# A change to a kernel

A Trainium2 kernel in Tile. Each change is traced through the code before it is run; then its result is given, and at the end why.

## The inputs

From the reference program:

~~~python
D_MODEL = 1024
BATCH = 1
SEQ = 2048
DEPTH = 2
CHUNK = 64
N_META = 16
EPS = 1e-6
N_EVEN = (DEPTH + 1) // 2
N_ODD = DEPTH // 2
CONV_W = 4
LRU_WIDTH = D_MODEL
LRU_BLOCKS = 4
LRU_BLOCK = LRU_WIDTH // LRU_BLOCKS
RG_LRU_C = 8.0
SSD_WIDTH = D_MODEL
SSD_HEAD_DIM = 64
SSD_HEADS = SSD_WIDTH // SSD_HEAD_DIM
SSD_GROUPS = 2
SSD_HPG = SSD_HEADS // SSD_GROUPS
SSD_STATE = 128
SSD_CHUNK = CHUNK
SSD_CONV_DIM = SSD_WIDTH + 2 * SSD_GROUPS * SSD_STATE
EVEN_SPLITS = (LRU_WIDTH, 2 * LRU_WIDTH, 2 * LRU_WIDTH + SSD_WIDTH,
               2 * LRU_WIDTH + SSD_WIDTH + SSD_CONV_DIM)
EVEN_IN = 2 * LRU_WIDTH + SSD_WIDTH + SSD_CONV_DIM + SSD_HEADS
EVEN_MIX = LRU_WIDTH + SSD_WIDTH
SB_HEADS = 16
SB_HEAD_DIM = D_MODEL // SB_HEADS
SB_WIDTH = SB_HEADS * SB_HEAD_DIM
SB_BLOCK = 128
ODD_IN = 4 * SB_WIDTH
kernel_name = 'hybrid_rglru_ssd_stickbreaking_meta'
~~~

The reference program's inputs, by name, type and shape:

~~~text
x: float32 [1, 2048, 1024]
meta: float32 [16, 1024]
even_norm: float32 [1, 1024]
even_w_in: float32 [1, 1024, 4624]
lru_conv_w: float32 [1, 4, 1024]
lru_conv_b: float32 [1, 1024]
lru_w_a: float32 [1, 4, 256, 256]
lru_b_a: float32 [1, 1024]
lru_w_x: float32 [1, 4, 256, 256]
lru_b_x: float32 [1, 1024]
lru_lambda: float32 [1, 1024]
ssd_conv_w: float32 [1, 4, 1536]
ssd_conv_b: float32 [1, 1536]
ssd_dt_bias: float32 [1, 16]
ssd_a_log: float32 [1, 16]
ssd_d: float32 [1, 16]
ssd_norm: float32 [1, 1024]
even_w_out: float32 [1, 2048, 1024]
odd_norm: float32 [1, 1024]
odd_w_in: float32 [1, 1024, 4096]
odd_w_out: float32 [1, 1024, 1024]
final_norm: float32 [1024]
~~~

## The kernel

This version passes the check below. Parts that the changes do not touch are left out, as marked.

~~~python
from contextlib import ExitStack
import concourse.bass as bass
import concourse.tile as tile
from concourse import mybir
from concourse.masks import make_identity
from concourse._compat import with_exitstack
F32 = mybir.dt.float32
F32R = mybir.dt.float32r
F16 = mybir.dt.float16
I32 = mybir.dt.int32
AF = mybir.ActivationFunctionType
ALU = mybir.AluOpType
AX = mybir.AxisListType
PSUM = bass.MemoryType.PSUM
DRAM = bass.MemoryType.DRAM
P = 128
D = 1024
KT = 8
NM = 16
SEQ = 2048
L = NM + SEQ
EPS = 1e-6
HEADS = 16
EXP_MASK = 0x7F800000
TILES = [(0, NM)] + [(NM + P * i, P) for i in range(SEQ // P)]
NT = len(TILES)
CHUNKS = [(0, 412), (412, 412), (824, 412), (1236, 412), (1648, 416)]
CW = 416
@with_exitstack
def trunk_kernel(ctx: ExitStack, tc: tile.TileContext, a: dict, out: bass.AP, stop=None):
    nc = tc.nc
    V, S, G, T = nc.vector, nc.scalar, nc.gpsimd, nc.tensor
    def pool(name, bufs=1, side="left", space=None, stack=None):
        kw = dict(name=name, bufs=bufs, reuse_waits="tile")
        if space is not None:
            kw["space"] = space
        if side == "right":
            kw["side"] = "right"
        return (stack or ctx).enter_context(tc.tile_pool(**kw))
# ... lines 40 to 48 left out
    ya_d = dram.tile([2, P, KT, L], F16, name="ya_d")
    xbc_d = dram.tile([P, 12, L], F32, name="xbc_d")
    z_d = dram.tile([L, D], F32, name="z_d")
    ac_d = dram.tile([HEADS, NT, P], F32, name="ac_d")
    h1_d = dram.tile([L, D], F32, name="h1_d")
    o_d = dram.tile([P, KT, SEQ], F32, name="o_d")
    ident = const.tile([P, P], F32, name="ident")
    make_identity(nc, ident)
    ones = const.tile([P, P], F32, name="ones")
    V.memset(ones, 1.0)
    tri = const.tile([P, P], F32, name="tri")
    G.affine_select(out=tri, in_=ones, pattern=[[1, P]], compare_op=ALU.is_ge,
                    fill=0.0, base=0, channel_multiplier=-1)
    nhalf = const.tile([P, 1], F32, name="nhalf")
    V.memset(nhalf, -0.5)
    uh = slab.tile([P, KT, L], F16, name="uh")
    ul = slab.tile([P, KT, L], F16, name="ul")
    def rows(t):
        t0, n = TILES[t]
        return meta if t == 0 else x[0, t0 - NM:t0 - NM + n, :]
    def pow2_floor(dst, src):
        V.tensor_scalar(out=dst, in0=src, scalar1=1e-30, scalar2=None, op0=ALU.max)
        V.tensor_scalar(out=dst.bitcast(I32), in0=dst.bitcast(I32), scalar1=EXP_MASK,
                        scalar2=None, op0=ALU.bitwise_and)
    def rstd_of(ss, n, width, k=1.0):
        r = small.tile([P, 1], F32, name="rstd")
        V.tensor_scalar(out=r[:n], in0=ss[:n], scalar1=1.0 / (width * k * k),
                        scalar2=EPS / (k * k), op0=ALU.mult, op1=ALU.add)
        G.tensor_tensor(out=r[:n], in0=r[:n], in1=nhalf[:n], op=ALU.pow)
        return r
    def scaled_gain(p, src, name):
        row = p.tile([P, D], F32, name=name)
        nc.sync.dma_start(out=row, in_=src.rearrange("(o n) -> o n", o=1).to_broadcast([P, D]))
        m = small.tile([P, 1], F32, name="gm")
        V.tensor_reduce(out=m, in_=row, op=ALU.max, axis=AX.X, apply_absolute_value=True)
        p2 = small.tile([P, 1], F32, name="gp")
        pow2_floor(p2, m)
        r = small.tile([P, 1], F32, name="gr")
        V.reciprocal(out=r, in_=p2)
        V.tensor_scalar(out=row, in0=row, scalar1=r, scalar2=512.0, op0=ALU.mult, op1=ALU.mult)
        inv = const.tile([P, 1], F32, name=name + "_inv")
        V.tensor_scalar(out=inv, in0=p2, scalar1=1.0 / 512.0, scalar2=None, op0=ALU.mult)
        return row, inv
    class WPrep:
        def __init__(self, wp, ps_pool, inv_u, width, groups):
            self.wp, self.ps, self.inv_u, self.width = wp, ps_pool, inv_u, width
            self.groups, self.raws, self.ready = groups, {}, {}
        def load(self, i):
            if i >= len(self.groups):
                return
            src = self.groups[i]
            n = src.shape[1]
            raw = self.wp.tile([P, KT, self.width], F32, name="wraw", bufs=2)
            nc.sync.dma_start(out=raw[:, :, :n], in_=src.rearrange("(k p) c -> p k c", p=P))
            self.raws[i] = raw, n
        def scale(self, i):
            if i >= len(self.groups):
                return
            raw, n = self.raws[i]
            m = small.tile([P, 1], F32, name="wm")
            V.tensor_reduce(out=m, in_=raw[:, :, :n], op=ALU.max, axis=AX.XY, apply_absolute_value=True)
            ps = self.ps.tile([P, 1], F32, name="wps", tag="misc")
            T.matmul(ps, ones, m, start=True, stop=True)
            p2 = small.tile([P, 1], F32, name="wp2")
            pow2_floor(p2, ps)
            s = small.tile([P, 1], F32, name="ws")
            V.reciprocal(out=s, in_=p2)
            V.tensor_scalar(out=s, in0=s, scalar1=16384.0, scalar2=None, op0=ALU.mult)
            c = small.tile([P, 1], F32, name="wc", bufs=4)
# ... lines 118 to 120 left out
        def split(self, i):
            if i >= len(self.groups):
                return
            raw, n = self.raws.pop(i)
            s, c = self.ready[i]
            hi = self.wp.tile([P, KT, self.width], F16, name="whi", bufs=2)
            lo = self.wp.tile([P, KT, self.width], F16, name="wlo", bufs=2)
            S.activation(out=hi[:, :, :n], in_=raw[:, :, :n], func=AF.Copy, scale=s)
            V.scalar_tensor_tensor(out=lo[:, :, :n], in0=raw[:, :, :n], scalar=s, in1=hi[:, :, :n],
                                   op0=ALU.mult, op1=ALU.subtract)
            self.ready[i] = hi, lo, c
        def take(self, i):
            return self.ready.pop(i)
    def mm3(ps, lhs, rhs, nk, start=True, stop=True):
        lh, ll = lhs
        rh, rl = rhs
        for k in range(nk):
            T.matmul(ps, lh(k), rh(k), start=start and k == 0, stop=False)
            T.matmul(ps, lh(k), rl(k), start=False, stop=False)
            T.matmul(ps, ll(k), rh(k), start=False, stop=stop and k == nk - 1)
    def softplus(p, xin, dst, n, rows_=P):
        shape = list(xin.shape)
        t = [p.tile([P] + shape[1:], F32, name=f"sp{n}{i}") for i in range(3)]
        e, s2, q = [v[:rows_] for v in t]
        V.scalar_tensor_tensor(out=e, in0=xin, scalar=-1.0, in1=xin, op0=ALU.mult, op1=ALU.max)
        S.activation(out=e, in_=e, func=AF.Exp, scale=-1.0)
        V.tensor_scalar(out=q, in0=e, scalar1=2.0, scalar2=None, op0=ALU.add)
        V.reciprocal(out=q, in_=q)
        V.tensor_tensor(out=e, in0=e, in1=q, op=ALU.mult)
        V.tensor_tensor(out=s2, in0=e, in1=e, op=ALU.mult)
        V.tensor_scalar(out=q, in0=s2, scalar1=1.0 / 17, scalar2=None, op0=ALU.mult)
        for d in (15, 13, 11, 9, 7, 5, 3):
            V.scalar_tensor_tensor(out=q, in0=q, scalar=1.0 / d, in1=s2, op0=ALU.add, op1=ALU.mult)
        V.scalar_tensor_tensor(out=q, in0=q, scalar=1.0, in1=e, op0=ALU.add, op1=ALU.mult)
        V.tensor_scalar(out=e, in0=xin, scalar1=0.0, scalar2=None, op0=ALU.max)
        V.scalar_tensor_tensor(out=dst, in0=q, scalar=2.0, in1=e, op0=ALU.mult, op1=ALU.add)
    prm = const.tile([P, KT, 9], F32, name="prm")
    scv = const.tile([P, 12, 5], F32, name="scv")
    nsp = const.tile([P, KT], F32, name="nsp")
    psp = const.tile([P, KT], F32, name="psp")
    ysc = const.tile([P, 2 * KT], F32, name="ysc")
    def split_transposed(src, n, hi, lo, k0, c0, ps_pool):
        tr = ps_pool.tile([P, 4, P], F32, name="tr", bufs=2)
        for k in range(4):
            T.transpose(tr[:, k, :n], src[:n, k * P:(k + 1) * P], ident[:n, :n])
        S.activation(out=hi[:, k0:k0 + 4, c0:c0 + n], in_=tr[:, :, :n], func=AF.Copy)
        V.tensor_tensor(out=lo[:, k0:k0 + 4, c0:c0 + n], in0=tr[:, :, :n],
                        in1=hi[:, k0:k0 + 4, c0:c0 + n], op=ALU.subtract)
    def normalise(src, n, grow, junk):
        ss = small.tile([P, 1], F32, name="ss")
        S.activation(out=junk[:n], in_=src[:n], func=AF.Square, accum_out=ss[:n])
        r = rstd_of(ss, n, D)
        V.scalar_tensor_tensor(out=src[:n], in0=src[:n], scalar=r[:n], in1=grow[:n],
                               op0=ALU.mult, op1=ALU.mult)
    groups = []
    for j in range(4):
        groups.append(w_in0[:, 256 * j:256 * j + 256])
        groups.append(w_in0[:, 1024 + 256 * j:1280 + 256 * j])
    groups.append(w_in0[:, 4608:4624])
    for j in range(6):
        groups.append(w_in0[:, 3072 + 256 * j:3328 + 256 * j])
    for j in range(4):
        groups.append(w_in0[:, 2048 + 256 * j:2304 + 256 * j])
    sA = ctx.enter_context(ExitStack())
    wp = pool("wp", stack=sA)
    psA = pool("psA", bufs=1, space=PSUM, stack=sA)
    with ExitStack() as s0:
# ... lines 188 to 190 left out
        prep = WPrep(wp, psA, inv0, 256, groups)
        prep_load, prep_scale, prep_split = prep.load, prep.scale, prep.split
        ready = prep.ready
        for t in range(NT):
            t0, n = TILES[t]
            xt = p0.tile([P, D], F32, name="xt", bufs=4)
# ... lines 197 to 202 left out
            jk = p0.tile([P, D], F16, name="jk", bufs=2)
# ... lines 204 to 207 left out
        pr = p01.tile([9, D], F32, name="pr")
# ... lines 209 to 212 left out
        pq = p01.tile([5, 1536], F32, name="pq")
        nc.sync.dma_start(out=pq[0:4], in_=a["ssd_conv_w"][0])
        nc.sync.dma_start(out=pq[4:5], in_=a["ssd_conv_b"])
        tp = psA.tile([P, KT, 9], F32, name="tp", tag="misc")
        for k in range(KT):
            T.transpose(tp[:, k, :], pr[:, k * P:(k + 1) * P], ident[:9, :9])
        V.tensor_copy(out=prm, in_=tp)
        tq = psA.tile([P, 12, 5], F32, name="tq", tag="misc")
        for k in range(12):
            T.transpose(tq[:, k, :], pq[:, k * P:(k + 1) * P], ident[:5, :5])
        V.tensor_copy(out=scv, in_=tq)
        nl = p01.tile([P, KT], F32, name="nl")
        V.tensor_scalar(out=nl, in0=prm[:, :, 7], scalar1=-1.0, scalar2=None, op0=ALU.mult)
        softplus(p01, nl, psp, "a")
        V.tensor_scalar(out=nsp, in0=psp, scalar1=-8.0, scalar2=None, op0=ALU.mult)
        V.tensor_scalar(out=psp, in0=psp, scalar1=8.0, scalar2=None, op0=ALU.mult)
    bg = []
    def step(n=1):
        for _ in range(n):
            if bg:
                bg.pop(0)()
    def feature_chunk(hi, lo, h, c0, n):
        ps = psA.tile([P, CW], F32, name="acc", bufs=4)
        mm3(ps[:, :n],
            (lambda k: hi[:, k, h * P:(h + 1) * P], lambda k: lo[:, k, h * P:(h + 1) * P]),
            (lambda k: uh[:, k, c0:c0 + n], lambda k: ul[:, k, c0:c0 + n]), KT)
        return ps
    def conv_block(p, ps, c0, n, cvec, wv, bv, wlast, xprev, dst, defer):
        xin = p.tile([P, 3 + CW], F32, name="xin", bufs=3)
        S.activation(out=xin[:, 3:3 + n], in_=ps[:, :n], func=AF.Copy, scale=cvec)
# ... lines 243 to 247 left out
        S.activation(out=dst[:, c0:c0 + n], in_=ps[:, :n], func=AF.Identity, scale=wlast, bias=bv)
# ... lines 249 to 253 left out
    with ExitStack() as sl:
        lr = pool("lr", bufs=1, side="right", stack=sl)
        for j in range(4):
            hi, lo, c = ready.pop(gi)
            lx = []
            for h in range(2):
                kt = 2 * j + h
                wl = small.tile([P, 1], F32, name="wl")
                V.tensor_scalar(out=wl, in0=prm[:, kt, 3:4], scalar1=c, scalar2=None, op0=ALU.mult)
                lxt = lr.tile([P, L], F32, name="lx", bufs=2)
# ... lines 264 to 278 left out
            for nm in ("lru_w_a", "lru_w_x"):
                graw = lr.tile([P, 2, 256], F32, name="graw", bufs=1)
                nc.sync.dma_start(out=graw, in_=a[nm][0, j].rearrange("(k p) c -> p k c", p=P))
                gh = lr.tile([P, 2, 256], F32R, name="gh", bufs=2)
                gl = lr.tile([P, 2, 256], F32R, name="gl", bufs=2)
# ... lines 284 to 286 left out
            R = [lr.tile([P, L], F32, name="R", bufs=2) for _ in range(2)]
            I = [lr.tile([P, L], F32, name="I", bufs=2) for _ in range(2)]
            H = [lr.tile([P, L], F32, name="H", bufs=2) for _ in range(2)]
            for ci, (c0, n) in enumerate(CHUNKS):
                xh = lr.tile([P, 2, CW], F32R, name="xh", bufs=2)
                xl = lr.tile([P, 2, CW], F32R, name="xl", bufs=2)
# ... lines 293 to 296 left out
                for h in range(2):
                    kt = 2 * j + h
                    for w, dst, bi in ((gw[0], R, 5), (gw[1], I, 6)):
                        ps = psA.tile([P, CW], F32, name="acc", bufs=4)
# ... lines 301 to 307 left out
            def chain(h, kt, R, I, H):
                q = lr.tile([P, L // 2], F32, name="q", bufs=1)
# ... lines 310 to 329 left out
            for h in range(2):
                kt = 2 * j + h
                for ci, (c0, n) in enumerate(CHUNKS):
                    ps = feature_chunk(hi, lo, h, c0, n)
                    sg = lr.tile([P, CW], F32, name="sg", bufs=2)
# ... lines 335 to 340 left out
                m = small.tile([P, 1], F32, name="ym")
                V.tensor_reduce(out=m, in_=H[h], op=ALU.max, axis=AX.X, apply_absolute_value=True)
                p2 = small.tile([P, 1], F32, name="yp")
                pow2_floor(p2, m)
                s = small.tile([P, 1], F32, name="ysx")
# ... lines 346 to 355 left out
    V.tensor_scalar(out=ysc[:, KT:], in0=prm[:, :, 8], scalar1=1.0 / 1024.0, scalar2=None, op0=ALU.mult)
    sB = ctx.enter_context(ExitStack())
    dtp = pool("dtp", side="right", stack=sB)
    da = dtp.tile([P, NT, HEADS], F32, name="da")
    dtt = dtp.tile([P, NT, HEADS], F32, name="dtt")
    act = dtp.tile([P, NT, HEADS], F32, name="act")
    eac = dtp.tile([P, NT, HEADS], F32, name="eac")
    ela = dtp.tile([P, NT, HEADS], F32, name="ela")
    dst_ = dtp.tile([P, NT, HEADS], F32, name="dst_")
    dsk = dtp.tile([P, HEADS], F32, name="dsk")
# ... lines 366 to 370 left out
    dps = psA.tile([P, NT, HEADS], F32, name="dps", tag="misc")
# ... lines 372 to 376 left out
    with ExitStack() as sd:
        pd = pool("pd", side="right", stack=sd)
        db = pd.tile([P, HEADS], F32, name="db")
        al = pd.tile([P, HEADS], F32, name="al")
        for dst, nm in ((db, "ssd_dt_bias"), (al, "ssd_a_log"), (dsk, "ssd_d")):
            nc.sync.dma_start(out=dst, in_=a[nm].to_broadcast([P, HEADS]))
        S.activation(out=al, in_=al, func=AF.Exp)
        V.tensor_scalar(out=al, in0=al, scalar1=-1.0, scalar2=None, op0=ALU.mult)
        V.memset(dtt[:, 0, :], 0.0)
        V.memset(da[:, 0, :], 0.0)
        for r0, ts_ in ((NM, slice(0, 1)), (P, slice(1, NT))):
            nn = ts_.stop - ts_.start
            xx = pd.tile([P, nn, HEADS], F32, name="xx%d" % nn)[:r0]
# ... lines 390 to 396 left out
        cps = psA.tile([P, NT * HEADS], F32, name="cps", tag="misc")
        T.matmul(cps, tri, daf, start=True, stop=True)
        lps = psA.tile([P, NT * HEADS], F32, name="lps", tag="misc")
        T.matmul(lps, ones, daf, start=True, stop=True)
        actf = act.rearrange("p t h -> p (t h)")
        V.tensor_copy(out=actf, in_=cps)
        S.activation(out=eac.rearrange("p t h -> p (t h)"), in_=actf, func=AF.Exp)
        S.activation(out=ela.rearrange("p t h -> p (t h)"), in_=lps, func=AF.Exp)
        dsf = dst_.rearrange("p t h -> p (t h)")
        V.tensor_tensor(out=dsf, in0=lps, in1=actf, op=ALU.subtract)
        S.activation(out=dsf, in_=dsf, func=AF.Exp)
        V.tensor_tensor(out=dsf, in0=dsf, in1=dtt.rearrange("p t h -> p (t h)"), op=ALU.mult)
        for q in range(0, NT, 4):
            m = min(4, NT - q)
            aps = psA.tile([HEADS, 4, P], F32, name="aps", tag="misc")
            for i in range(m):
                T.matmul(aps[:, i, :], da[:, q + i, :], tri, start=True, stop=True)
            asb = pd.tile([HEADS, 4, P], F32, name="asb")
# ... lines 415 to 417 left out
    with ExitStack() as sx:
        xb = pool("xb", bufs=1, stack=sx)
        for j in range(6):
            hi, lo, c = ready.pop(gi)
            for h in range(2):
                b = 2 * j + h
                wl = small.tile([P, 1], F32, name="wl")
                V.tensor_scalar(out=wl, in0=scv[:, b, 3:4], scalar1=c, scalar2=None, op0=ALU.mult)
                cv = xb.tile([P, L], F32, name="cv", bufs=2)
# ... lines 427 to 437 left out
        woh = wo.tile([P, 16, D], F16, name="woh")
        wol = wo.tile([P, 16, D], F16, name="wol")
        wmx = small.tile([P, 16], F32, name="wmx")
        def wo_pass1(k):
            wr = xb.tile([P, D], F32, name="wr", bufs=3)
            nc.sync.dma_start(out=wr, in_=w_out0[k * P:(k + 1) * P, :])
            V.tensor_scalar(out=wr, in0=wr, scalar1=ysc[:, k:k + 1], scalar2=None, op0=ALU.mult)
            V.tensor_reduce(out=wmx[:, k:k + 1], in_=wr, op=ALU.max, axis=AX.X, apply_absolute_value=True)
        wst = const.tile([P, 16], F32, name="wst")
        woc = const.tile([P, 1], F32, name="woc")
        def wo_scale():
            m = small.tile([P, 1], F32, name="wm")
            V.tensor_reduce(out=m, in_=wmx, op=ALU.max, axis=AX.X)
            ps = psA.tile([P, 1], F32, name="wps", tag="misc")
            T.matmul(ps, ones, m, start=True, stop=True)
            p2 = small.tile([P, 1], F32, name="wp2")
            pow2_floor(p2, ps)
            s = small.tile([P, 1], F32, name="ws")
            V.reciprocal(out=s, in_=p2)
            V.tensor_scalar(out=wst, in0=ysc, scalar1=s, scalar2=16384.0, op0=ALU.mult, op1=ALU.mult)
            V.tensor_scalar(out=woc, in0=p2, scalar1=1.0 / 16384.0, scalar2=None, op0=ALU.mult)
        def wo_pass2(k):
            wr = xb.tile([P, D], F32, name="wr", bufs=3)
            nc.sync.dma_start(out=wr, in_=w_out0[k * P:(k + 1) * P, :])
            S.activation(out=woh[:, k, :], in_=wr, func=AF.Copy, scale=wst[:, k:k + 1])
            V.scalar_tensor_tensor(out=wol[:, k, :], in0=wr, scalar=wst[:, k:k + 1], in1=woh[:, k, :],
                                   op0=ALU.mult, op1=ALU.subtract)
# ... lines 465 to 467 left out
        for j in range(4):
            hi, lo, c = ready.pop(gi)
            for t in range(NT):
                t0, n = TILES[t]
                ps = psA.tile([P, CW], F32, name="acc", bufs=4)
# ... lines 473 to 475 left out
                zt = xb.tile([P, 256], F32, name="zt", bufs=3)
# ... lines 477 to 487 left out
    with ExitStack() as sb:
# ... lines 489 to 493 left out
        for g in range(2):
            st = pb1.tile([P, 512], F32, name="st%d" % g)
            V.memset(st, 0.0)
            stt.append(st)
        def bc(ap, n, m):
            return ap[:n].unsqueeze(2).to_broadcast([n, m, 64])
        def v3(ap):
            return ap.rearrange("p (h d) -> p h d", d=64)
        B = {}
        def loads_a(t):
            t0, n = TILES[t]
            b = B[t] = {}
            b["xs"] = pb.tile([P, 12, P], F32, name="xs", bufs=2)
            nc.sync.dma_start(out=b["xs"][:, :, :n], in_=xbc_d[:, :, t0:t0 + n])
            b["acr"] = []
            for g in range(4):
                acr = pb.tile([P, 4, P], F32, name="acr", bufs=5)
                nc.sync.dma_start(out=acr[:n, :, :n],
                                  in_=ac_d[4 * g:4 * g + 4, t, :n].unsqueeze(0).to_broadcast([n, 4, n]))
                b["acr"].append(acr)
        def load_z(t):
            t0, n = TILES[t]
            b = B[t]
            b["sz"] = pb.tile([P, D], F32, name="sz", bufs=1)
            nc.sync.dma_start(out=b["sz"][:n], in_=z_d[t0:t0 + n, :])
        def load_y(t):
            t0, n = TILES[t]
            b = B[t]
            b["ya"] = pb.tile([P, 2, KT, P], F16, name="ya", bufs=1)
            nc.sync.dma_start(out=b["ya"][:, 0, :, :n], in_=ya_d[0, :, :, t0:t0 + n])
            nc.sync.dma_start(out=b["ya"][:, 1, :, :n], in_=ya_d[1, :, :, t0:t0 + n])
        def load_h(t):
            t0, n = TILES[t]
            b = B[t]
            b["h"] = pb.tile([P, D], F32, name="h", bufs=1)
            nc.sync.dma_start(out=b["h"][:n], in_=rows(t))
        def s1(t):
# ... lines 531 to 533 left out
            gps = qb.tile([P, 2, P], F32, name="gps", tag="gb")
            for g in range(2):
                T.matmul(gps[:n, g, :n], xs[:, 8 + g, :n], xs[:, 10 + g, :n], start=True, stop=True)
            gm = pb1.tile([P, 2, P], F32, name="gmk")
            V.tensor_tensor(out=gm[:n, :, :n], in0=gps[:n, :, :n],
                            in1=tri[:n, :n].unsqueeze(1).to_broadcast([n, 2, n]), op=ALU.mult)
            bps = qb.tile([P, 2, P], F32, name="bps", tag="gb")
            for g in range(2):
                T.transpose(bps[:n, g, :], xs[:, 8 + g, :n], ident)
            bt = b["bt"] = pb1.tile([P, 2, P], F32, name="bt")
            S.activation(out=bt[:n], in_=bps[:n], func=AF.Copy)
            X = b["X"] = pb1.tile([P, D], F32, name="X")
            for k0 in (0, 4):
                xps = qb.tile([P, 512], F32, name="tr", bufs=2)
                for k in range(4):
                    T.transpose(xps[:n, k * P:(k + 1) * P], xs[:, k0 + k, :n], ident)
                S.activation(out=X[:n, k0 * P:k0 * P + 512], in_=xps[:n], func=AF.Copy)
            xd = b["xd"] = pb1.tile([P, D], F32, name="xd")
            xe = b["xe"] = pb1.tile([P, D], F32, name="xe")
# ... lines 553 to 555 left out
            for g in range(4):
                acr = b["acr"][g]
                for e in range(4):
                    hh = 4 * g + e
                    V.tensor_scalar(out=acr[:n, e, :n], in0=acr[:n, e, :n], scalar1=act[:n, t, hh:hh + 1],
                                    scalar2=0.0, op0=ALU.subtract, op1=ALU.min)
                S.activation(out=acr[:n, :, :n], in_=acr[:n, :, :n], func=AF.Exp)
                V.tensor_tensor(out=acr[:n, :, :n], in0=acr[:n, :, :n],
                                in1=gm[:n, g // 2, :n].unsqueeze(1).to_broadcast([n, 4, n]), op=ALU.mult)
            b["y"] = pb1.tile([P, D], F32, name="y")
        def s2(t, g):
            t0, n = TILES[t]
            b = B[t]
            gs = slice(512 * g, 512 * g + 512)
            hs = slice(8 * g, 8 * g + 8)
            st = stt[g]
            yo = qb.tile([P, 512], F32, name="sac", bufs=3)
            T.matmul(yo[:n], b["xs"][:, 10 + g, :n], st, start=True, stop=True)
            yd = qb.tile([P, 512], F32, name="sac", bufs=3)
            for e in range(8):
                T.matmul(yd[:n, 64 * e:64 * e + 64], b["acr"][2 * g + e // 4][:n, e % 4, :n],
                         b["xd"][:n, 512 * g + 64 * e:512 * g + 64 * e + 64], start=True, stop=True)
            dsp = qb.tile([P, 512], F32, name="sac", bufs=3)
            T.matmul(dsp, b["bt"][:n, g, :], b["xe"][:n, gs], start=True, stop=True)
            y = b["y"][:n, gs]
            G.tensor_tensor(out=v3(st), in0=v3(st), in1=bc(ela[:, t, hs], P, 8), op=ALU.mult)
            V.tensor_tensor(out=v3(y), in0=v3(yo[:n]), in1=bc(eac[:, t, hs], n, 8), op=ALU.mult)
            V.tensor_tensor(out=y, in0=y, in1=yd[:n], op=ALU.add)
            V.tensor_tensor(out=st, in0=st, in1=dsp, op=ALU.add)
            V.tensor_tensor(out=y, in0=y, in1=b["X"][:n, gs], op=ALU.add)
            V.tensor_tensor(out=y, in0=y, in1=b["sz"][:n, gs], op=ALU.mult)
            ss = small.tile([P, 1], F32, name="ssb")
            S.activation(out=b["xd"][:n, gs], in_=y, func=AF.Square, accum_out=ss[:n])
            r = rstd_of(ss, n, 512, 1024.0)
            S.activation(out=y, in_=y, func=AF.Copy, scale=r[:n])
        def s3(t):
            t0, n = TILES[t]
            b = B[t]
            b["yb"] = pb1.tile([P, 2, KT, P], F16, name="yb")
            for k0 in (0, 4):
                split_transposed(b["y"][:, k0 * P:k0 * P + 512], n, b["yb"][:, 0], b["yb"][:, 1], k0, 0, qb)
        def o_part(t, part):
            t0, n = TILES[t]
            b = B[t]
            if part == 0:
                b["ops"] = [qb.tile([P, 512], F32, name="ops%d" % h) for h in range(2)]
            y = b["ya"] if part == 0 else b["yb"]
            for h in range(2):
                hs = slice(512 * h, 512 * h + 512)
                mm3(b["ops"][h][:n],
                    (lambda k: y[:, 0, k, :n], lambda k: y[:, 1, k, :n]),
                    (lambda k: woh[:, 8 * part + k, hs], lambda k: wol[:, 8 * part + k, hs]),
                    KT, start=part == 0, stop=part == 1)
        def o_done(t):
            t0, n = TILES[t]
            b = B[t]
            h1 = b["h"]
            for h in range(2):
                hs = slice(512 * h, 512 * h + 512)
                V.scalar_tensor_tensor(out=h1[:n, hs], in0=b["ops"][h][:n], scalar=woc[:n], in1=h1[:n, hs],
                                       op0=ALU.mult, op1=ALU.add)
            nc.sync.dma_start(out=h1_d[t0:t0 + n, :], in_=h1[:n])
            normalise(h1, n, g1row, pb1.tile([P, D], F16, name="jkb"))
        def u_part(t):
            t0, n = TILES[t]
            for k0 in (0, 4):
                split_transposed(B[t]["h"][:, k0 * P:k0 * P + 512], n, uh, ul, k0, t0, qb)
            del B[t]
        loads_a(0)
# ... lines 625 to 649 left out
    if stop == "B":
# ... lines 651 to 654 left out
        nc.sync.dma_start(out=a["dbg_ul"], in_=ul)
        return
    with ExitStack() as sc:
        wp1 = pool("wp1", stack=sc)
        pc = pool("pc", stack=sc)
        qc = pool("qc", space=PSUM, stack=sc)
        onehot = pc.tile([P, 528], F32, name="onehot")
        V.memset(onehot[:, 0:400], 0.0)
        V.tensor_copy(out=onehot[:, 400:528], in_=ident)
        zero = pc.tile([P, 1], F32, name="zero")
        V.memset(zero, 0.0)
        class PSWrap:
            def tile(self, shape, dt, name=None, tag=None):
                return qc.tile(shape, dt, name=name, tag="acc")
        groups = []
        for p in range(8):
            for i in (1, 2, 0, 3):
                groups.append(w_in1[:, D * i + P * p:D * i + P * p + P])
        prep = WPrep(wp1, PSWrap(), inv1, P, groups)
        DN = 2.0 ** -16
        pairs = {}
        done = {-1: 4}
        def split_ps(ps, shape, hname, lname, bufs=2):
            h = pc.tile([P] + shape, F16, name=hname, bufs=bufs)
            l = pc.tile([P] + shape, F16, name=lname, bufs=bufs)
            S.activation(out=h, in_=ps, func=AF.Copy, scale=DN)
            V.scalar_tensor_tensor(out=l, in0=ps, scalar=DN, in1=h, op0=ALU.mult, op1=ALU.subtract)
            return h, l
        def proj(p):
            yield lambda: p < 2 or done[p - 2] == 4
            d = pairs[p] = {"q": {}, "g": {}}
            gi = 4 * p
            if p == 0:
                prep.load(0)
                prep.load(1)
                prep.scale(0)
                prep.split(0)
            def ahead(i, stage):
                if stage == 0:
                    prep.load(i + 1)
                elif stage == 1:
                    prep.scale(i)
                else:
                    prep.split(i)
            d["k"] = kk = pc.tile([P, 2, L], F16, name="kk", bufs=2)
            def fchunk(hi, lo, c0, n, res):
                ps = qc.tile([P, 512], F32, name="acc")
                res.append(ps)
                for k0 in range(0, KT, 2):
                    mm3(ps[:, :n], (lambda k: hi[:, k0 + k, :], lambda k: lo[:, k0 + k, :]),
                        (lambda k: uh[:, k0 + k, c0:c0 + n], lambda k: ul[:, k0 + k, c0:c0 + n]), 2,
                        start=k0 == 0, stop=k0 == KT - 2)
                    yield
            hi, lo, ck = prep.take(gi)
            for ci, (c0, n) in enumerate(CHUNKS):
                res = []
                yield from fchunk(hi, lo, c0, n, res)
                h, l = split_ps(res[0][:, :n], [n], "sth", "stl")
                nc.sync.dma_start(out=kk[0:64, 0, c0:c0 + n], in_=h[0:64])
                nc.sync.dma_start(out=kk[64:P, 0, c0:c0 + n], in_=l[0:64])
                nc.sync.dma_start(out=kk[0:64, 1, c0:c0 + n], in_=l[64:P])
                nc.sync.dma_start(out=kk[64:P, 1, c0:c0 + n], in_=h[64:P])
                if ci < 3:
                    ahead(gi + 1, ci)
                yield
            hi, lo, cv = prep.take(gi + 1)
            d["v"] = vv = pc.tile([P, 2, NT, P], F16, name="vv", bufs=2)
            co = pc.tile([P, 1], F32, name="co", bufs=2)
            V.tensor_scalar(out=co, in0=cv, scalar1=2.0, scalar2=None, op0=ALU.mult)
            d["co"] = co
            for gix, tg in enumerate(([0], [1, 2, 3, 4], [5, 6, 7, 8], [9, 10, 11, 12], [13, 14, 15, 16])):
                ps = qc.tile([P, 4, P], F32, name="acc")
                for ti, t in enumerate(tg):
                    t0, n = TILES[t]
                    mm3(ps[:n, ti, :],
                        (lambda k: uh[:, k, t0:t0 + n], lambda k: ul[:, k, t0:t0 + n]),
                        (lambda k: hi[:, k, :], lambda k: lo[:, k, :]), KT)
                    yield
                vh, vl = vv[:n, 0, tg[0]:tg[-1] + 1, :], vv[:n, 1, tg[0]:tg[-1] + 1, :]
                S.activation(out=vh, in_=ps[:n, :len(tg), :], func=AF.Copy, scale=DN)
                V.scalar_tensor_tensor(out=vl, in0=ps[:n, :len(tg), :], scalar=DN, in1=vh,
                                       op0=ALU.mult, op1=ALU.subtract)
                if gix < 3:
                    ahead(gi + 2, gix)
                yield
            hi, lo, cq = prep.take(gi + 2)
            cz = pc.tile([P, 1], F32, name="cz", bufs=2)
            V.tensor_scalar(out=cz, in0=ck, scalar1=cq, scalar2=2.0 ** 29, op0=ALU.mult, op1=ALU.mult)
            ncz = pc.tile([P, 1], F32, name="ncz", bufs=2)
            V.tensor_scalar(out=ncz, in0=cz, scalar1=-1.0, scalar2=None, op0=ALU.mult)
            d["cz"], d["ncz"] = cz, ncz
            for ci in range(4):
                c0 = NM + 512 * ci
                yield lambda: done[p - 1] >= ci
                res = []
                yield from fchunk(hi, lo, c0, 512, res)
                h = pc.tile([P, 512], F16, name="sth", bufs=2)
                qt = pc.tile([P, 3, 512], F16, name="qt", bufs=5)
                S.activation(out=h, in_=res[0], func=AF.Copy, scale=DN)
                V.scalar_tensor_tensor(out=qt[:, 2, :], in0=res[0], scalar=DN, in1=h,
                                       op0=ALU.mult, op1=ALU.subtract)
                for hd in range(2):
                    for s0 in (0, 64):
                        nc.sync.dma_start(out=qt[s0:s0 + 64, hd, :], in_=h[64 * hd:64 * hd + 64])
                d["q"][ci] = qt
                if ci < 3:
                    ahead(gi + 3, ci)
                yield
            d["ready"] = True
            hi, lo, cg = prep.take(gi + 3)
            for ci in range(4):
                c0 = NM + 512 * ci
                yield lambda: done[p - 1] >= ci + 1
                res = []
                yield from fchunk(hi, lo, c0, 512, res)
                sg = pc.tile([P, 512], F32, name="sg", bufs=4)
                S.activation(out=sg, in_=res[0], func=AF.Sigmoid, scale=cg)
                V.scalar_tensor_tensor(out=sg, in0=res[0], scalar=cg, in1=sg, op0=ALU.mult, op1=ALU.mult)
                d["g"][ci] = sg
                if ci < 3:
                    ahead(gi + 4, ci)
                yield
        def attn(p):
            d = pairs[p]
            units = []
            for i in range(4):
                top = NM + 512 * (i + 1)
                for k0 in [NM + 512 * m for m in range(i, 0, -1)] + [0]:
                    units.append((i, k0, (512 if k0 else 528), k0 + (512 if k0 else 528) == top))
            carry = {}
            def zstep(u, hd, j, store):
                i, k0, w, diag = u
                wd = w - 512 + P * (j + 1) if diag else w
                zp = qc.tile([P, 1024], F32, name="zp", bufs=2)
                kk, qt = d["k"], d["q"][i]
                for c0 in range(0, wd, 512):
                    n = min(512, wd - c0)
                    ks = slice(k0 + c0, k0 + c0 + n)
                    T.matmul(zp[:, c0:c0 + n], qt[:, hd, P * j:P * j + P], kk[:, hd, ks],
                             start=True, stop=False)
                    hp = slice(64 * hd, 64 * hd + 64)
                    T.matmul(zp[:, c0:c0 + n], qt[hp, 2, P * j:P * j + P], kk[hp, hd, ks],
                             start=False, stop=True)
                wt = pc.tile([P, 528], F32, name="wt", bufs=16)
                e = pc.tile([P, 529], F32, name="e", bufs=4)
                S.activation(out=e[:, :wd], in_=zp[:, :wd], func=AF.Sigmoid, scale=d["ncz"])
                S.activation(out=wt[:, :wd], in_=zp[:, :wd], func=AF.Sigmoid, scale=d["cz"])
                if diag:
                    G.memset(e[:, wd:wd + 1], 0.0)
                    V.tensor_tensor_scan(out=e[:, :wd][:, ::-1], data0=e[:, :wd][:, ::-1],
                                         data1=onehot[:, 528 - wd:][:, ::-1], initial=0.0,
                                         op0=ALU.mult, op1=ALU.max)
                else:
                    cr = carry[hd, j]
                    G.tensor_copy(out=e[:, wd:wd + 1], in_=cr)
                    V.tensor_tensor_scan(out=e[:, :wd][:, ::-1], data0=e[:, :wd][:, ::-1],
                                         data1=zero.to_broadcast([P, wd]), initial=cr,
                                         op0=ALU.mult, op1=ALU.max)
                if k0:
                    cr = pc.tile([P, 1], F32, name="carry", bufs=20)
                    G.tensor_copy(out=cr, in_=e[:, 0:1])
                    carry[hd, j] = cr
                V.tensor_tensor(out=wt[:, :wd], in0=wt[:, :wd], in1=e[:, 1:wd + 1], op=ALU.mult)
                store[hd, j] = wt
            def zsteps(u, store):
                for hd in range(2):
                    for j in range(4):
                        zstep(u, hd, j, store)
                        yield
            def tstep(u, sub, store):
                i, k0, w, diag = u
                off, kn, vt, jmin = sub
                r = []
                for hd in range(2):
                    tp = qc.tile([P, 512], F32, name="tp", bufs=2)
                    for j in range(jmin, 4):
                        T.transpose(tp[:kn, P * j:P * j + P], store[hd, j][:, off:off + kn], ident)
                    hi = pc.tile([P, 512], F16, name="hi", bufs=4)
                    lo = pc.tile([P, 512], F16, name="lo", bufs=4)
                    js = slice(P * jmin, 512)
                    S.activation(out=hi[:kn, js], in_=tp[:kn, js], func=AF.Copy, scale=32768.0)
                    V.scalar_tensor_tensor(out=lo[:kn, js], in0=tp[:kn, js], scalar=32768.0, in1=hi[:kn, js],
                                           op0=ALU.mult, op1=ALU.subtract)
                    r.append((hi, lo))
                return r
            def pstep(op, sub, r, first, last):
                off, kn, vt, jmin = sub
                js = slice(P * jmin, 512)
                vv = d["v"]
                for q, (vi, wi) in enumerate(((0, 0), (1, 0), (0, 1))):
                    for hd in range(2):
                        T.matmul(op[64 * hd:64 * hd + 64, js], vv[:kn, vi, vt, 64 * hd:64 * hd + 64],
                                 r[hd][wi][:kn, js], start=first and q == 0, stop=last and q == 2)
            def subs_of(u):
                i, k0, w, diag = u
                r = []
                for m in range(4):
                    o = (NM if k0 == 0 else 0) + P * m
                    r.append((o, P, (k0 + o - NM) // P + 1, m if diag else 0))
                if k0 == 0:
                    r.append((0, NM, 0, 0))
                return r
            store = {}
            for _ in zsteps(units[0], store):
                yield
            pend = None
            for ui, u in enumerate(units):
                i, k0, w, diag = u
                if diag:
                    op = qc.tile([P, 512], F32, name="op", bufs=1)
                nstore = {}
                zs = zsteps(units[ui + 1], nstore) if ui + 1 < len(units) else iter(())
                subs = subs_of(u)
                for si, sub in enumerate(subs):
                    r = tstep(u, sub, store)
                    next(zs, None)
                    if pend is not None:
                        pend()
                    next(zs, None)
                    first, last = diag and si == 0, k0 == 0 and si == len(subs) - 1
                    def pend(op=op, sub=sub, r=r, first=first, last=last, i=i):
                        pstep(op, sub, r, first, last)
                        if last:
                            og = pc.tile([P, 512], F32, name="og", bufs=2)
                            V.scalar_tensor_tensor(out=og, in0=op, scalar=d["co"], in1=d["g"][i],
                                                   op0=ALU.mult, op1=ALU.mult)
                            nc.sync.dma_start(out=o_d[:, p, 512 * i:512 * i + 512], in_=og)
                            done[p] += 1
                    if k0 == 0 and si == len(subs) - 1:
                        pend()
                        pend = None
                    yield
                for _ in zs:
                    pass
                store = nstore
        def all_proj():
            for p in range(8):
                yield from proj(p)
        stream = all_proj()
        gate = [None]
        def advance():
            if gate[0] is not None:
                if not gate[0]():
                    return False
                gate[0] = None
            gate[0] = next(stream, None)
            return True
        acc = 0.0
        for p in range(8):
            done[p] = 0
            while not pairs.get(p, {}).get("ready"):
                assert advance()
            for _ in attn(p):
                acc += 1.75
                while acc >= 1.0:
                    acc -= 1.0
                    advance()
    if stop == "C":
        nc.sync.dma_start(out=a["dbg_o"], in_=o_d)
        return
    with ExitStack() as se:
        pe = pool("pe", bufs=2, stack=se)
        pe1 = pool("pe1", bufs=1, stack=se)
        qe = pool("qe", bufs=2, space=PSUM, stack=se)
        fg = pe1.tile([P, D], F32, name="fg")
        nc.sync.dma_start(out=fg, in_=a["final_norm"].rearrange("(o n) -> o n", o=1).to_broadcast([P, D]))
        w1h = pe1.tile([P, KT, D], F32R, name="w1h")
        w1l = pe1.tile([P, KT, D], F32R, name="w1l")
        for k in range(KT):
            wr = pe.tile([P, D], F32, name="wr")
# ... lines 925 to 927 left out
        def d_load(t):
            ot = pe.tile([P, KT, P], F32, name="ot")
            nc.sync.dma_start(out=ot, in_=o_d[:, :, P * t:P * t + P])
            h1 = pe.tile([P, D], F32, name="hd")
            nc.sync.dma_start(out=h1, in_=h1_d[NM + P * t:NM + P * t + P, :])
            oh = pe.tile([P, KT, P], F32R, name="oh")
            ol = pe.tile([P, KT, P], F32R, name="ol")
            S.activation(out=oh, in_=ot, func=AF.Copy)
            V.tensor_tensor(out=ol, in0=ot, in1=oh.bitcast(F32), op=ALU.subtract)
            return h1, oh, ol
        nxt = d_load(0)
        for t in range(SEQ // P):
            h1, oh, ol = nxt
            pss = []
            for h in range(2):
                hs = slice(512 * h, 512 * h + 512)
                ps = qe.tile([P, 512], F32, name="po%d" % h)
                mm3(ps, (lambda k: oh[:, k, :], lambda k: ol[:, k, :]),
                    (lambda k: w1h[:, k, hs], lambda k: w1l[:, k, hs]), KT)
                pss.append(ps)
            if t + 1 < SEQ // P:
                nxt = d_load(t + 1)
            for h in range(2):
                hs = slice(512 * h, 512 * h + 512)
                V.tensor_tensor(out=h1[:, hs], in0=h1[:, hs], in1=pss[h], op=ALU.add)
            jk = pe.tile([P, D], F16, name="jke")
            ss = small.tile([P, 1], F32, name="sse")
# ... lines 955 to 958 left out
_INS = ['x', 'meta', 'even_norm', 'even_w_in', 'lru_conv_w', 'lru_conv_b', 'lru_w_a', 'lru_b_a',
# ... lines 960 to 962 left out
_OUTS = [((1, 2048, 1024), 'float32')]
def kernel(**inputs):
# ... lines 965 to 968 left out
    from concourse.bass_utils import run_bass_kernel_spmd as _run
    nc = _bacc.Bacc("TRN2", target_bir_lowering=False, num_devices=1)
    arrays, args = {}, {}
    for name in _INS:
        v = _np.ascontiguousarray(inputs[name])
        arrays[f"in_{name}_dram"] = v
        args[name] = nc.dram_tensor(f"in_{name}_dram", v.shape, _mybir.dt.from_np(v.dtype), kind="ExternalInput").ap()
    shape, dtype = _OUTS[0]
    res = nc.dram_tensor("out_0_dram", shape, _mybir.dt.from_np(_np.dtype(dtype)), kind="ExternalOutput").ap()
    with _tile.TileContext(nc) as tc:
        trunk_kernel(tc, args, res)
    r = _run(nc, [arrays], core_ids=[0])
    return r.results[0]["out_0_dram"]
~~~

## The check

Each version is built for the chip and then run in the instruction-level simulator with its race detector on. The run must end, and the outputs must be finite and agree with the reference within bounds. A version can fail by a data race, a semaphore race, a deadlock, NaN or inf, wrong values, a read of memory that it has not written, or a refusal by the build. The simulator fills memory that was never written with NaN and refuses most reads of bytes that still belong to an earlier tile. Tile gives a tile its slot at its first write; tiles of one tag take their slots in the order in which the code first writes them, while other ready work may be reordered; a deadlock over slots is found when the kernel is built.

## Change 1, to the kernel above

~~~diff
--- before.py
+++ after.py
@@ -22,6 +22,7 @@
 EPS = 1e-6
 HEADS = 16
 EXP_MASK = 0x7F800000
+POOLW = (1, 3, 5, 7)
 TILES = [(0, NM)] + [(NM + P * i, P) for i in range(SEQ // P)]
 NT = len(TILES)
 CHUNKS = [(0, 412), (412, 412), (824, 412), (1236, 412), (1648, 416)]
@@ -658,14 +659,16 @@
         wp1 = pool("wp1", stack=sc)
         pc = pool("pc", stack=sc)
         qc = pool("qc", space=PSUM, stack=sc)
-        onehot = pc.tile([P, 528], F32, name="onehot")
-        V.memset(onehot[:, 0:400], 0.0)
-        V.tensor_copy(out=onehot[:, 400:528], in_=ident)
+        onehot = pc.tile([P, 512], F32, name="onehot")
+        V.memset(onehot[:, 0:384], 0.0)
+        V.tensor_copy(out=onehot[:, 384:512], in_=ident)
+        inj = pc.tile([P, 2, 8, NM + 1], F32, name="inj")
+        V.memset(inj, 0.0)
         zero = pc.tile([P, 1], F32, name="zero")
         V.memset(zero, 0.0)
         class PSWrap:
             def tile(self, shape, dt, name=None, tag=None):
-                return qc.tile(shape, dt, name=name, tag="acc")
+                return qc.tile(shape, dt, name=name, tag="acc", bufs=2)
         groups = []
         for p in range(8):
             for i in (1, 2, 0, 3):
@@ -698,7 +701,7 @@
                     prep.split(i)
             d["k"] = kk = pc.tile([P, 2, L], F16, name="kk", bufs=2)
             def fchunk(hi, lo, c0, n, res):
-                ps = qc.tile([P, 512], F32, name="acc")
+                ps = qc.tile([P, 512], F32, name="acc", bufs=2)
                 res.append(ps)
                 for k0 in range(0, KT, 2):
                     mm3(ps[:, :n], (lambda k: hi[:, k0 + k, :], lambda k: lo[:, k0 + k, :]),
@@ -723,7 +726,7 @@
             V.tensor_scalar(out=co, in0=cv, scalar1=2.0, scalar2=None, op0=ALU.mult)
             d["co"] = co
             for gix, tg in enumerate(([0], [1, 2, 3, 4], [5, 6, 7, 8], [9, 10, 11, 12], [13, 14, 15, 16])):
-                ps = qc.tile([P, 4, P], F32, name="acc")
+                ps = qc.tile([P, 4, P], F32, name="acc", bufs=2)
                 for ti, t in enumerate(tg):
                     t0, n = TILES[t]
                     mm3(ps[:n, ti, :],
@@ -778,31 +781,28 @@
             d = pairs[p]
             units = []
             for i in range(4):
-                top = NM + 512 * (i + 1)
-                for k0 in [NM + 512 * m for m in range(i, 0, -1)] + [0]:
-                    units.append((i, k0, (512 if k0 else 528), k0 + (512 if k0 else 528) == top))
+                for m in range(i, -1, -1):
+                    units.append((i, NM + 512 * m, m == i))
+                units.append((i, 0, False))
             carry = {}
+            def zmul(zp, hd, i, j, ks):
+                kk, qt = d["k"], d["q"][i]
+                hp = slice(64 * hd, 64 * hd + 64)
+                T.matmul(zp, qt[:, hd, P * j:P * j + P], kk[:, hd, ks], start=True, stop=False)
+                T.matmul(zp, qt[hp, 2, P * j:P * j + P], kk[hp, hd, ks], start=False, stop=True)
             def zstep(u, hd, j, store):
-                i, k0, w, diag = u
-                wd = w - 512 + P * (j + 1) if diag else w
-                zp = qc.tile([P, 1024], F32, name="zp", bufs=2)
-                kk, qt = d["k"], d["q"][i]
-                for c0 in range(0, wd, 512):
-                    n = min(512, wd - c0)
-                    ks = slice(k0 + c0, k0 + c0 + n)
-                    T.matmul(zp[:, c0:c0 + n], qt[:, hd, P * j:P * j + P], kk[:, hd, ks],
-                             start=True, stop=False)
-                    hp = slice(64 * hd, 64 * hd + 64)
-                    T.matmul(zp[:, c0:c0 + n], qt[hp, 2, P * j:P * j + P], kk[hp, hd, ks],
-                             start=False, stop=True)
-                wt = pc.tile([P, 528], F32, name="wt", bufs=16)
-                e = pc.tile([P, 529], F32, name="e", bufs=4)
+                i, k0, diag = u
+                wd = P * (j + 1) if diag else 512
+                zp = qc.tile([P, 512], F32, name="zp", bufs=3)
+                zmul(zp[:, :wd], hd, i, j, slice(k0, k0 + wd))
+                wt = pc.tile([P, 512], F32, name="wt", bufs=16)
+                e = pc.tile([P, 513], F32, name="e", bufs=4)
                 S.activation(out=e[:, :wd], in_=zp[:, :wd], func=AF.Sigmoid, scale=d["ncz"])
                 S.activation(out=wt[:, :wd], in_=zp[:, :wd], func=AF.Sigmoid, scale=d["cz"])
                 if diag:
                     G.memset(e[:, wd:wd + 1], 0.0)
                     V.tensor_tensor_scan(out=e[:, :wd][:, ::-1], data0=e[:, :wd][:, ::-1],
-                                         data1=onehot[:, 528 - wd:][:, ::-1], initial=0.0,
+                                         data1=onehot[:, 512 - wd:][:, ::-1], initial=0.0,
                                          op0=ALU.mult, op1=ALU.max)
                 else:
                     cr = carry[hd, j]
@@ -810,19 +810,43 @@
                     V.tensor_tensor_scan(out=e[:, :wd][:, ::-1], data0=e[:, :wd][:, ::-1],
                                          data1=zero.to_broadcast([P, wd]), initial=cr,
                                          op0=ALU.mult, op1=ALU.max)
-                if k0:
+                if k0 > NM:
                     cr = pc.tile([P, 1], F32, name="carry", bufs=20)
                     G.tensor_copy(out=cr, in_=e[:, 0:1])
                     carry[hd, j] = cr
-                V.tensor_tensor(out=wt[:, :wd], in0=wt[:, :wd], in1=e[:, 1:wd + 1], op=ALU.mult)
+                else:
+                    G.tensor_copy(out=inj[:, i % 2, 4 * hd + j, NM:NM + 1], in_=e[:, 0:1])
+                weng = G if (4 * hd + j) % 8 in POOLW else V
+                weng.tensor_tensor(out=wt[:, :wd], in0=wt[:, :wd], in1=e[:, 1:wd + 1], op=ALU.mult)
                 store[hd, j] = wt
+            def mstep(u, store):
+                i = u[0]
+                zp = qc.tile([P, 8, NM], F32, name="zp", bufs=3)
+                for hd in range(2):
+                    for j in range(4):
+                        zmul(zp[:, 4 * hd + j, :], hd, i, j, slice(0, NM))
+                wm = pc.tile([P, 8, NM], F32, name="wm", bufs=2)
+                em = pc.tile([P, 8, NM + 1], F32, name="em", bufs=2)
+                G.memset(em[:, :, NM:NM + 1], 0.0)
+                S.activation(out=em[:, :, 0:NM], in_=zp, func=AF.Sigmoid, scale=d["ncz"])
+                S.activation(out=wm, in_=zp, func=AF.Sigmoid, scale=d["cz"])
+                ef = em.rearrange("p a b -> p (a b)")[:, ::-1]
+                V.tensor_tensor_scan(out=ef, data0=ef, data1=inj[:, i % 2].rearrange("p a b -> p (a b)")[:, ::-1],
+                                     initial=0.0, op0=ALU.mult, op1=ALU.max)
+                V.tensor_tensor(out=wm, in0=wm, in1=em[:, :, 1:NM + 1], op=ALU.mult)
+                for hd in range(2):
+                    for j in range(4):
+                        store[hd, j] = wm[:, 4 * hd + j, :]
             def zsteps(u, store):
+                if u[1] == 0:
+                    mstep(u, store)
+                    yield
+                    return
                 for hd in range(2):
                     for j in range(4):
                         zstep(u, hd, j, store)
                         yield
             def tstep(u, sub, store):
-                i, k0, w, diag = u
                 off, kn, vt, jmin = sub
                 r = []
                 for hd in range(2):
@@ -846,20 +870,16 @@
                         T.matmul(op[64 * hd:64 * hd + 64, js], vv[:kn, vi, vt, 64 * hd:64 * hd + 64],
                                  r[hd][wi][:kn, js], start=first and q == 0, stop=last and q == 2)
             def subs_of(u):
-                i, k0, w, diag = u
-                r = []
-                for m in range(4):
-                    o = (NM if k0 == 0 else 0) + P * m
-                    r.append((o, P, (k0 + o - NM) // P + 1, m if diag else 0))
+                i, k0, diag = u
                 if k0 == 0:
-                    r.append((0, NM, 0, 0))
-                return r
+                    return [(0, NM, 0, 0)]
+                return [(P * m, P, (k0 - NM) // P + m + 1, m if diag else 0) for m in range(4)]
             store = {}
             for _ in zsteps(units[0], store):
                 yield
             pend = None
             for ui, u in enumerate(units):
-                i, k0, w, diag = u
+                i, k0, diag = u
                 if diag:
                     op = qc.tile([P, 512], F32, name="op", bufs=1)
                 nstore = {}
~~~

### Trace

1. The hunks in order.
- New constant `POOLW = (1, 3, 5, 7)`.
- `onehot` shrinks to 512 columns; new SBUF tile `inj` [P, 2, 8, 17], zeroed on VectorE.
- PSUM tag "acc" in `qc` gets `bufs=2` in `PSWrap`, in `fchunk` and in the V projection.
- `units` become triples, with a separate meta unit `(i, 0, False)`. New `zmul`; `zp` is [P, 512] with `bufs=3`; `wt` 512 and `e` 513 columns.
- The diagonal scan slices `onehot[:, 512 - wd:]`.
- The carry test becomes `k0 > NM`, else GpSimd writes `inj`. The `wt` multiply goes to GpSimd for odd indices. New `mstep` (tags "zp", "wm", "em"); `zsteps` branches.
- `tstep` drops an unpack; `subs_of` and the unit loop take triples.

2. PSUM banks in `qc`. Before: acc 1, zp 2 × 2 banks, tp 2, op 1, total 8. After: acc 2, zp 3 × 1 (512 fp32 is 2 KiB; the [P, 8, 16] tile pads to one bank), tp 2, op 1, total 8. All three users of "acc" state `bufs=2`. The count equals the eight banks.

3. SBUF per partition. New: `inj` 2·8·17·4 = 1088 B, `wm` 2 × 512 = 1024 B, `em` 2 × 544 = 1088 B, sum 3200 B. Freed: `wt` 16 × 64 = 1024 B, `e` 4 × 64 = 256 B, `onehot` 64 B. Net growth is about 1.9 KB. The lines that create `const`, `small` and `slab` are left out, so the total cannot be formed.

4. Unit order. i=0: (0,16,diag), (0,0). i=1: (1,528,diag), (1,16), (1,0). i=3: (3,1552,diag), (3,1040), (3,528), (3,16), (3,0). Every meta unit follows the unit with `k0 == 16`, which takes the `else` branch and writes `inj`. Keys: i=3, j=3 gives `slice(1552, 2064)`, ending at L = 2064. Value tiles: k0=16 gives vt 1..4, k0=1552 gives 13..16, meta gives 0, all below NT = 17.

5. Diagonal scan. For j=0, wd=128 and `onehot[:, 384:]` is `ident`. For j=3, wd=512, column 384+p holds the one. Query row p of block j sits at position k0 + 128j + p, which is column wd − 128 + p. The reversed scan from 0 stays 0 above that column and becomes 1 there, so `e[:, 1:wd + 1]` gives weight only to strictly earlier keys. Column wd is set by `G.memset(e[:, wd:wd + 1], 0.0)`.

6. Carry. Does a non-diagonal unit read a carry of its own i? (1,16) reads `carry[hd, j]` written by (1,528), since 528 > 16. (3,16) reads that of (3,528). For i=0 no non-diagonal `zstep` runs, so no lookup occurs. At most 16 carries are live against 20 slots.

7. Meta scan values. `ef` has 8·17 = 136 columns, walked from 135 down. Column 135 is segment 7, index 16: data0 is 0 from `G.memset(em[:, :, NM:NM + 1], 0.0)`, so the state is max(0·state, inj) = inj, the product over keys 16 and up, which is non-negative. Indices 15..0 multiply by the sigmoid, with data1 zero from `V.memset(inj, 0.0)`. Column 118, segment 6 index 16, resets again because the state is finite and data0 is 0. `wm *= em[:, :, 1:NM + 1]` takes the suffix product after each key, the same recurrence the 528-wide unit ran over its first 16 columns. Both views are contiguous, so the merges `(a b)` are valid.

8. Are all eight `inj` entries written before `mstep` reads them? For i=0, p=0: `zsteps(units[0], store)` runs all eight steps, then `mstep` is reached by the first `next(zs, None)` at ui=0. For i=1 the eight steps of (1,16) run during ui=2 (four subs, two `next` each), and `mstep` is traced at ui=3. During a meta unit (one sub) two steps of the next diagonal run by `next`, the other six in `for _ in zs`. That diagonal has k0 > 16 for i ≥ 1 and leaves `inj` alone. Slot `i % 2` is rewritten at i+2, after the earlier scan in trace order; GpSimd write and VectorE read are on one tile, where Tile places the semaphores.

9. PSUM groups in `mstep`. Eight groups share one bank on all quadrants. The Trainium skill, "PSUM — Partial Sum Buffer", states that a first matmul clears the written-bits of the bank but not the data, and that matmuls complete in program order. Each `zmul` issues `start=True` then `start=False, stop=True` before the next group starts, so no group is open when bits are cleared, and finished columns keep their sums.

10. Row tiles. The same page warns that TensorE writes from different row tiles into one bank collide, and Tile gives such a pair queue order only. In `mstep` the sequence alternates a 128-row matmul with a 64-row one: rows 0–63 for hd=0, rows 64–127 for hd=1. Between the last `hp = 0:64` matmul (j=3) and the first `hp = 64:128` one stands the full-array `start=True` matmul of group 4, which shares rows with both. Two disjoint row tiles are never neighbours. The Trainium skill does not say explicitly how a full-array matmul orders against a half tile beyond program-order start and end; this stays a residual risk.

11. Operand legality. GpSimd touches `wt`, `e`, `inj`, `em`, all SBUF fp32, none PSUM. Both activations on `zp` run on ScalarE, so no second engine reads the bank. Both scan inputs start at partition 0. GpSimd neighbours: `memset`/`tensor_copy` into `e[:, wd]` then the multiply reading it, on the same partitions and hence the same Q7 core, with the dependency tracked as well. The transpose of `wm[:, 4 * hd + j, :][:, 0:16]` is [128, 16] into `tp[:16]`, matching `kn = NM`.

12. Slots. "wt": eight in `store`, eight in `nstore`, 16 slots. A new tile reuses one from two `zstep` units back, whose transposes are all traced earlier. "wm": read by `tstep` one unit later, two slots, next allocation a whole i later. "zp": released by the two sigmoids, which need "e" (released after the multiply) and "wt". "hi"/"lo": four slots, `pend` lag of one sub, unchanged. No wait points at a later instruction.

13. `op` and the gates. `first` holds at the diagonal's si=0 (jmin=0, all 512 columns), `last` at the meta unit's single sub, where `pend()` runs at once. The diagonal of i=0 is no longer last, and its final `pend` runs inside the meta unit. Is `d["g"][i]` present? Yields before `pend` for i=0: 8 + 4 = 12 (before: 8 + 4), 21 advances; g[0] needs about 7, with `done[p - 1]` = 4. Yields per pair: 8 + 40 + 4 = 52, as before (8 + 44), so projection interleaving, `d["q"][ci]` and the `assert advance()` gates see identical counts.

14. Weighing. No fault follows from the printed lines. Residual risks, in order: a flag on the mixed-row matmuls into one bank in `mstep`, an SBUF overflow from 1.9 KB of growth, a refusal of a new operand form. The riskiest new access is the scan's read of `em` column 16 and of `inj`, closed by `G.memset(em[:, :, NM:NM + 1], 0.0)` and `V.memset(inj, 0.0)`. The version is expected to pass.

Verdict before the run: it passes the check (chance of passing: 77 in 100).

### Result

The version failed with a data race.

~~~text
PsumBankConflict: PSUM bank conflict (core 0): PE WRITE(zp_14361) and the earlier PE WRITE(zp_14361) both use PSUM bank 3, partitions 0-31, and nothing orders them: the earlier instruction is PE instruction #16984 and engine PE is only synchronized with PE instructions through #16936. PSUM collision: two Tensor Engine matmuls from different row tiles (stationary operands at SBUF partitions 0 and 64, tiling mode 64x128) write the same PSUM bank quadrant (partitions 0-127 and 0-127) without ordering. The PE array runs different row tiles of one tiling mode concurrently; on trn2 this is NRT error 1004 (PSUM_COLLISION) at 4 or more fp32 columns per matmul and silently wrong sums at 1-2 columns.
Prior Instruction I-14369 :  PE Matmult out=[dt.float32@zp_14361_set+48:[[128, 128], [1, 16]]] in=[dt.float16@kk_13389_set:[[4128, 64], [1, 16]], dt.float16@qt_14047_set+1408:[[1536, 64], [1, 128]]] start_tensor_calc=False stop_tensor_calc=True tile_size=(64, 128) tile_position=(0, 0) ldweights=False 
Current Instruction I-14371 :  PE Matmult out=[dt.float32@zp_14361_set+64:[[128, 128], [1, 16]]] in=[dt.float16@kk_13389_set+266256:[[4128, 64], [1, 16]], dt.float16@qt_14047_set+99328:[[1536, 64], [1, 128]]] start_tensor_calc=False stop_tensor_calc=True tile_size=(64, 128) tile_position=(64, 0) ldweights=False 
~~~

## Trying a fix

The message names two TensorE writes to one `zp` in bank 3. The prior I-14369 writes columns 48–63 from row tile (0, 0): group 3, `hd` 0, `j` 3. The current I-14371 writes columns 64–79 from (64, 0): group 4, `hd` 1, `j` 0. Both are the second `T.matmul` of `zmul`. The full-array matmul between them orders nothing, contrary to step 10, and Tile adds only queue order. The change's line `zp = qc.tile([P, 8, NM], F32, name="zp", bufs=3)` set it off by putting both heads in one bank; each `zstep` tile holds one head. A repair must give each head its own bank. Allocating in the `hd` loop does so within the three slots; a slot's reuse waits for its sigmoids. No other printed place mixes the two row tiles in one tile.

~~~diff
--- before.py
+++ after.py
@@ -822,13 +822,14 @@
             def mstep(u, store):
                 i = u[0]
-                zp = qc.tile([P, 8, NM], F32, name="zp", bufs=3)
-                for hd in range(2):
-                    for j in range(4):
-                        zmul(zp[:, 4 * hd + j, :], hd, i, j, slice(0, NM))
                 wm = pc.tile([P, 8, NM], F32, name="wm", bufs=2)
                 em = pc.tile([P, 8, NM + 1], F32, name="em", bufs=2)
                 G.memset(em[:, :, NM:NM + 1], 0.0)
-                S.activation(out=em[:, :, 0:NM], in_=zp, func=AF.Sigmoid, scale=d["ncz"])
-                S.activation(out=wm, in_=zp, func=AF.Sigmoid, scale=d["cz"])
+                for hd in range(2):
+                    zp = qc.tile([P, 4, NM], F32, name="zp", bufs=3)
+                    for j in range(4):
+                        zmul(zp[:, j, :], hd, i, j, slice(0, NM))
+                    hs = slice(4 * hd, 4 * hd + 4)
+                    S.activation(out=em[:, hs, 0:NM], in_=zp, func=AF.Sigmoid, scale=d["ncz"])
+                    S.activation(out=wm[:, hs, :], in_=zp, func=AF.Sigmoid, scale=d["cz"])
                 ef = em.rearrange("p a b -> p (a b)")[:, ::-1]
                 V.tensor_tensor_scan(out=ef, data0=ef, data1=inj[:, i % 2].rearrange("p a b -> p (a b)")[:, ::-1],
~~~

Each `zp` now receives half-array matmuls from one row tile only, and a reused slot waits for the sigmoids that read it. PSUM stays at eight banks and SBUF is unchanged. Both halves of `em` and `wm` are still written before the scan. The remaining risks are a half tile at row 64 followed by a full-array matmul in one bank, and a later fault hidden by this stop. Both weigh less than the closed conflict. Chance of passing: 85 in 100.

The patched version passed the check.

The run bears out the forecast: the message is gone and no hidden fault shows; the patched version was not run on a chip. The patch cures the fault, since the two row tiles no longer write one `zp`, and a slot is reused only after its sigmoids. It gives up the single meta bank and adds two sigmoids per `mstep`. "A repair must give each head its own bank" is too strict: a wait between the heads would order the pair as well.

## Why change 1 failed

The rule is in the message and in the Trainium skill, "PSUM — Partial Sum Buffer": different row tiles must not use one bank at the same time, and software has to synchronise them. Disjoint columns do not help.

Before the change each `zstep` allocated its own `zp` for one `hd`, and a slot was reused only after the sigmoids had read it.

Message and skill agree on error 1004 from 4 fp32 columns up, and these matmuls write 16. Whether the full-array matmul in between keeps the pair apart on a chip was not run; that it "orders nothing" is the check's account.

The trace in hindsight. Step 10 reached the exact pair, then lowered it to a residual risk: "Two disjoint row tiles are never neighbours." That holds for the queue, but the rule asks for synchronisation, not distance in the queue, and the step had itself noted that such a pair gets queue order only. Matmuls that start and end in program order can still overlap in flight, so one need not finish before a later one starts.

The printed code showed it: `zp` allocated outside `for hd` in `mstep`, both `hp` halves writing it, no other engine's access between.

Step 14's "No fault follows from the printed lines" is therefore false; the risk it ranked first was the fault. Step 13's "g[0] needs about 7" recounts to 5 advances (four `fchunk` yields, then `sg`), without effect. The bank count of step 2 and the slot release of step 12 hold, and the patched version rests on both.

To carry over. When a change merges several matmul outputs into one PSUM tile, list the start partition of each matmul's stationary operand. If two row tiles of one tiling mode write the same quadrant of that bank with no wait or explicit drain between them, count it as a conflict even when another matmul is issued in between.
